# A change to a kernel

A Trainium2 kernel in raw Bass. Each change is traced through the code before it is run; then its result is given, and at the end why.

## The inputs

From the reference program:

~~~python
D_MODEL = 1024
BATCH = 1
SEQ = 256
DEPTH = 2
EPS = 1e-6
D_MIX = D_MODEL
LRU_WIDTH = D_MIX // 2
LRU_BLOCKS = 8
LRU_BLOCK_W = LRU_WIDTH // LRU_BLOCKS
LRU_C = 8.0
CONV_W = 4
N_HEADS = 8
QK_NOPE = 64
QK_ROPE = 32
V_HEAD = 64
Q_LORA = 256
KV_LORA = 128
ROPE_THETA = 10000.0
Q_BLOCK = 128
IN_SPLITS = (LRU_WIDTH, 2 * LRU_WIDTH, 2 * LRU_WIDTH + Q_LORA,
             2 * LRU_WIDTH + Q_LORA + KV_LORA)
IN_COLS = 2 * LRU_WIDTH + Q_LORA + KV_LORA + QK_ROPE
D_FF_DENSE = 2816
N_EXPERTS = 8
TOP_K = 2
D_FF_EXPERT = 1792
N_DENSE = (DEPTH + 1) // 2
N_MOE = DEPTH // 2
kernel_name = "hymba_rglru_mla_moe_trunk"
_drawn_inputs = setup_inputs
def setup_inputs(seed: int = 0) -> dict:
    key = jax.random.key(seed)
    ks = jax.random.split(key, 32)
    f32 = jnp.float32
    def nrm(k, shape, fan_in):
        return jax.random.normal(k, shape, f32) * (fan_in ** -0.5)
    def gain(k, shape):
        return 1.0 + 0.02 * jax.random.normal(k, shape, f32)
    def bias(k, shape):
        return 0.02 * jax.random.normal(k, shape, f32)
    u = jax.random.uniform(ks[10], (DEPTH, LRU_WIDTH), f32, minval=0.9, maxval=0.999)
    a0 = u ** (1.0 / LRU_C)
    lru_lambda = jnp.log(a0) - jnp.log1p(-a0)
    return {
        "x": jax.random.normal(ks[0], (BATCH, SEQ, D_MODEL), f32),
        "positions": jnp.broadcast_to(jnp.arange(SEQ, dtype=jnp.int32), (BATCH, SEQ)),
        "norm_mix": gain(ks[1], (DEPTH, D_MODEL)),
        "w_in": nrm(ks[2], (DEPTH, D_MODEL, IN_COLS), D_MODEL),
        "conv_w": nrm(ks[3], (DEPTH, CONV_W, LRU_WIDTH), CONV_W),
        "conv_b": bias(ks[4], (DEPTH, LRU_WIDTH)),
        "lru_wa": nrm(ks[5], (DEPTH, LRU_BLOCKS, LRU_BLOCK_W, LRU_BLOCK_W), LRU_BLOCK_W),
        "lru_ba": bias(ks[6], (DEPTH, LRU_BLOCKS, LRU_BLOCK_W)),
        "lru_wx": nrm(ks[7], (DEPTH, LRU_BLOCKS, LRU_BLOCK_W, LRU_BLOCK_W), LRU_BLOCK_W),
        "lru_bx": bias(ks[8], (DEPTH, LRU_BLOCKS, LRU_BLOCK_W)),
        "lru_lambda": lru_lambda,
        "q_norm": gain(ks[11], (DEPTH, Q_LORA)),
        "w_uq": nrm(ks[12], (DEPTH, Q_LORA, N_HEADS * (QK_NOPE + QK_ROPE)), Q_LORA),
        "kv_norm": gain(ks[13], (DEPTH, KV_LORA)),
        "w_ukv": nrm(ks[14], (DEPTH, KV_LORA, N_HEADS * (QK_NOPE + V_HEAD)), KV_LORA),
        "w_out": nrm(ks[15], (DEPTH, D_MIX, D_MODEL), D_MIX),
        "norm_ffn": gain(ks[16], (DEPTH, D_MODEL)),
        "dense_w_gate": nrm(ks[17], (N_DENSE, D_MODEL, D_FF_DENSE), D_MODEL),
        "dense_w_up": nrm(ks[18], (N_DENSE, D_MODEL, D_FF_DENSE), D_MODEL),
        "dense_w_down": nrm(ks[19], (N_DENSE, D_FF_DENSE, D_MODEL), D_FF_DENSE),
        "router_w": nrm(ks[20], (N_MOE, D_MODEL, N_EXPERTS), D_MODEL),
        "expert_w_gate": nrm(ks[21], (N_MOE, N_EXPERTS, D_MODEL, D_FF_EXPERT), D_MODEL),
        "expert_w_up": nrm(ks[22], (N_MOE, N_EXPERTS, D_MODEL, D_FF_EXPERT), D_MODEL),
        "expert_w_down": nrm(ks[23], (N_MOE, N_EXPERTS, D_FF_EXPERT, D_MODEL), D_FF_EXPERT),
        "norm_final": gain(ks[24], (D_MODEL,)),
    }
def setup_inputs(seed=0):
    import zlib
    import numpy as np
    out = dict(_drawn_inputs(seed))
    spreads = {}
    factors = {'lru_ba': 21.452, 'lru_bx': 8.0, 'q_norm': 5.045, 'kv_norm': 3.364, 'norm_final': 8.116}
    for name, (base, spread) in spreads.items():
        noise = np.random.default_rng([zlib.crc32(name.encode()), seed]).standard_normal(out[name].shape)
        drawn = base * np.exp(spread * noise) if base else spread * noise
        out[name] = __import__('jax').numpy.asarray(drawn.astype(out[name].dtype))
    for name, factor in factors.items():
        out[name] = (out[name] * factor).astype(out[name].dtype)
    return out
~~~

## The kernel

This version passes the check below. Parts that the changes do not touch are left out, as marked.

~~~python
import math
from contextlib import ExitStack
import numpy as np
# ... lines 4 to 10 stand in the diff
AX = mybir.AxisListType.X
EPS = 1e-6
CONV_W = 4
N_HEADS = 8
QK_NOPE, QK_ROPE, V_HEAD = 64, 32, 64
QK = QK_NOPE + QK_ROPE
HALF = QK_ROPE // 2
ROPE_THETA = 10000.0
TOP_K = 2
LRU_C = 8.0
RAW = 7
SPLIT = 3
# ... lines 23 to 28 stand in the diff
    DEPTH, D, IN_COLS = w_in.shape
    SEQ = x.shape[1]
    NB = SEQ // P
    KT = D // P
    LW = conv_w.shape[2]
    LT = LW // P
    QL, KVL = w_uq.shape[1], w_ukv.shape[1]
    CT = (QL + KVL) // P
    ZT = IN_COLS - 2 * LW
    E = expert_w_gate.shape[1]
    DENSE_UNITS = dense_w_gate.shape[2] // FW
    UNITS = expert_w_gate.shape[3] // FW
# ... lines 41 to 43 left out
    assert NB == 2 and DEPTH == 2 and KT == 8 and LT == 4 and UNITS == 7 and SEQ == 256
# ... lines 45 to 63 left out
    with ctx:
        def sb(name, shape, dt=F32):
            return ctx.enter_context(nc.sbuf_tensor(name, shape, dt))
        def sem(name):
            return ctx.enter_context(nc.semaphore(name))
# ... lines 69 to 71 left out
        xs = sb("xs", [P, NB, D])
        xn = sb("xn", [P, NB, D])
        act_hi = sb("act_hi", [P, KT, SEQ], F32R)
        act_lo = sb("act_lo", [P, KT, SEQ], F32R)
# ... lines 76 to 89 left out
        vv = sb("vv", [P, NB, N_HEADS, V_HEAD])
        cn = tr[:, 0:CT, :].rearrange("p t n -> p (t n)").rearrange("p (b n) -> p b n", b=NB)
        qcat = xn[:, :, 0:N_HEADS * QK].rearrange("p b (h d) -> p b h d", h=N_HEADS)
# ... lines 93 to 99 left out
        ident = sb("ident", [P, P])
        mask = sb("mask", [P, 3 * P])
        rows = yg[0:102, 3, 0:P]
        prm = sb("prm", [P, 102])
        lru_c = sb("lru_c", [P, 4, DEPTH * LT])
# ... lines 105 to 117 left out
        mhalf = sb("mhalf", [P, 4])
        mx = sb("mx", [P, 2, 2])
        nmx = sb("nmx", [P, 2, 2])
        rs = sb("rs", [P, 2, 2])
        ri = sb("ri", [P, 2, 2])
        grow = xc[:, :, :].rearrange("p t n -> p (t n)")
        sg = yg[:, 0:2, :]
        hid = yg[:, 2:4, :]
# ... lines 126 to 144 stand in the diff
        rw = gg[:, 3, 0:KT * E]
        rw_hi, rw_lo = (w[:, 0, 1, 0:KT * E] for w in (sm_hi, sm_lo))
        lg, top, topi, topf = (gg[:, 2, 16 * k:16 * k + 16].rearrange("p (b e) -> p b e", b=NB) for k in range(4))
        topi = topi.bitcast(U32)
        oh = gg[:, 2, 64:64 + 2 * NB * E].rearrange("p (k b e) -> p k b e", k=2, b=NB)
        pick = gg[:, 3, 64:80].rearrange("p (b e) -> p b e", b=NB)
        gates, place = (gg[:, 3, 80 + NB * JOBS * k:80 + NB * JOBS * (k + 1)].rearrange("p (b e) -> p b e", b=NB) for k in range(2))
        i8 = sb("i8", [P, E])
# ... lines 153 to 157 left out
        bank = [ctx.enter_context(nc.psum_tensor(f"bank{i}", [P, 512], F32)) for i in range(8)]
        landed = [sem(f"landed{i}") for i in range(RAW)]
        hi_made, lo_made = sem("hi_made"), sem("lo_made")
        used = sem("used")
        x_in = [sem(f"x_in{b}") for b in range(NB)]
        rows_in, pos_in, rw_in, wout_s = sem("rows_in"), sem("pos_in"), sem("rw_in"), sem("stored")
        bd_in, grow_in = sem("bd_in"), sem("grow_in")
        bd_zero, consts = sem("bd_zero"), sem("consts")
        prm_t, prm_r = sem("prm_t"), sem("prm_r")
        lam_e, lru_r = sem("lam_e"), sem("lru_r")
        angle_r, trig_r = sem("angle_r"), sem("trig_r")
        ss_r, rstd_r, xn_v = sem("ss_r"), sem("rstd_r"), sem("xn_v")
        nT, nT_hi, nT_lo = sem("nT"), sem("nT_hi"), sem("nT_lo")
        xl_r, yg_r = sem("xl_r"), sem("yg_r")
        zss_r, zrstd_r, cn_r, kr_r, kr_c = sem("zss_r"), sem("zrstd_r"), sem("cn_r"), sem("kr_r"), sem("kr_c")
        cT, cT_hi, cT_lo = sem("cT"), sem("cT_hi"), sem("cT_lo")
        q_c, q_r, k_r, v_r = sem("q_c"), sem("q_r"), sem("k_r"), sem("v_r")
        xc_r, gate_p, gate_t = sem("xc_r"), sem("gate_p"), sem("gate_t")
        decay_r, a_r = sem("decay_r"), sem("a_r")
        sq_r, gin_r, gth_r, gg_r, iw_r = sem("sq_r"), sem("gin_r"), sem("gth_r"), sem("gg_r"), sem("iw_r")
        lru_o, lru_lo = sem("lru_o"), sem("lru_lo")
        qkT_p, qkT_r, s_p, s_r, p_r, pn_r, pT_p, pT_r, o_p, o_hi, o_lo = (
            sem("qkT_p"), sem("qkT_r"), sem("s_p"), sem("s_r"), sem("p_r"), sem("pn_r"), sem("pT_p"),
            sem("pT_r"), sem("o_p"), sem("o_hi"), sem("o_lo"))
        mix_r, first_rows = sem("mix_r"), sem("first_rows")
# ... lines 183 to 191 stand in the diff
        out_r = sem("out_r")
        a_ch, v_ch, g_ch = sem("scalar_step"), sem("vector_step"), sem("pool_step")
        def stepper(eng, s):
            n = [0]
            def step(*ins):
                n[0] += 1
                ins[-1].then_inc(s, 1)
                eng.wait_ge(s, n[0])
# ... lines 200 to 210 left out
        def mix_sources(l):
# ... lines 212 to 216 left out
            yield w_ukv.shape[2], KVL // P, by_tile(w_ukv[l])
            for k in range(0, KT, 2):
                yield D, 2, wout[:, k:k + 2, :]
        def load_ffn(eng, order, first, gate, up, down, i=0, pairs=True):
            g, u = by_tile(gate), by_tile(up)
            d = down.rearrange("(s p j) n -> s j p n" if pairs else "(s j p) n -> s j p n", p=P, j=2)
            for c, (kind, s, k) in enumerate(order):
                r = raw[:, raw_slot(first, c), :]
                eng.wait_ge(lo_made, nth(first, c, i) - RAW + 1)
                if kind == "gu":
                    dst = r.rearrange("p (k w n) -> p k w n", k=4, w=2)
                    for w, src in enumerate((g, u)):
                        eng.dma_start(dst[:, :, w, :], src[:, 4 * k:4 * k + 4, s * FW:(s + 1) * FW]
                                      ).then_inc(landed[raw_slot(first, c)], 16)
                else:
                    for j in range(2):
                        h = slice(j * CHUNK // 2, (j + 1) * CHUNK // 2)
# ... lines 234 to 281 left out
        def act_dense_ops(act, gu_done):
# ... lines 283 to 285 left out
            def split(s):
                act.wait_ge(hid_r, s + 1)
                act.activation(two(sm_hi[:, s % SLOTS]), two(hid), ACT.Copy).then_inc(hT_hi, 1)
            return finish, split
        def vec_dense_ops(dve):
# ... lines 291 to 295 left out
            def split(s):
                dve.wait_ge(hT_hi, s + 1)
                dve.tensor_tensor(two(sm_lo[:, s % SLOTS]), two(hid), two(sm_hi[:, s % SLOTS]).bitcast(F32),
                                  ALU.subtract).then_inc(hT_lo, 1)
            return finish, split
        def act_unit_ops(act, u0, t0, gu_done):
# ... lines 302 to 304 left out
            def turned(s):
                act.wait_ge(hT_p, t0 + s + 1)
                act.activation(sm_hi[:, s % SLOTS, 0, :], bank[6 + s % 2][:, 0:FW], ACT.Copy).then_inc(hT_hi, 1)
            return finish, turned
        def vec_unit_ops(dve, u0):
# ... lines 310 to 312 left out
            def turned(s):
                dve.wait_ge(hT_hi, u0 + s + 1)
                dve.tensor_tensor(sm_lo[:, s % SLOTS, 0, :], bank[6 + s % 2][:, 0:FW],
                                  sm_hi[:, s % SLOTS, 0, :].bitcast(F32), ALU.subtract).then_inc(hT_lo, 1)
# ... lines 317 to 319 left out
        def _(sp):
            for b in range(NB):
                sp.dma_start(xs[:, b, :], x[0, b * P:(b + 1) * P, :]).then_inc(x_in[b], 16)
            def load_mix(l, c0, c1):
                first = FIRST["mix", l]
                for c, (wd, k, src) in tuple(enumerate(mix_sources(l)))[c0:c1]:
# ... lines 326 to 329 left out
                    for j in range(2):
                        ks, ns = ((slice(j * k // 2, (j + 1) * k // 2), slice(0, wd)) if k > 1 else
                                  (slice(0, 1), slice(j * wd // 2, (j + 1) * wd // 2)))
                        sp.dma_start(dst[:, ks, ns], src[:, ks, ns]).then_inc(landed[s], 16)
            def load_gates(l):
                for w, src in enumerate((lru_wa, lru_wx)):
# ... lines 336 to 340 left out
            for v in (norm_mix.rearrange("l (k p) -> (l k) p", p=P),
                      norm_ffn.rearrange("l (k p) -> (l k) p", p=P),
# ... lines 343 to 349 left out
                sp.dma_start(rows[r0:r0 + v.shape[0], :], v).then_inc(rows_in, 16)
                r0 += v.shape[0]
# ... lines 352 to 367 left out
            sp.wait_ge(jobs_r, 1)
# ... lines 369 to 373 left out
            for b in range(NB):
                sp.wait_ge(out_r, b + 1)
                sp.dma_start(out[0, b * P:(b + 1) * P, :], xn[:, b, :]).then_inc(wout_s, 16)
            sp.wait_ge(wout_s, 16 * NB)
        @block.gpsimd
        def _(pool):
# ... lines 380 to 382 left out
            for j in range(HALF):
                pool.memset(inv[:, j:j + 1], float(np.float32(1.0) / np.float32(ROPE_THETA) ** np.float32(j / HALF)))
            pool.memset(xl[:, :, 0:CONV_W - 1], 0.0)
            step(pool.memset(ident[:], 0.0))
            pool.affine_select(out=ident[:], in_=ident[:], compare_op=ALU.not_equal, fill=1.0, base=0,
# ... lines 388 to 392 left out
            pool.iota(i8[:], pattern=[[1, E]], base=0, channel_multiplier=0,
                      allow_small_or_imprecise_dtypes=True).then_inc(consts, 1)
            def rms(k):
                for b in range(NB):
                    pool.wait_ge(ss_r, NB * k + b + 1)
                    step(pool.tensor_scalar(mean[:, b:b + 1], ssq[:, b:b + 1], 1.0 / D, EPS, ALU.mult, ALU.add))
                    pool.tensor_tensor(rstd[:, b:b + 1], mean[:, b:b + 1], mhalf[:, 0:1], ALU.pow).then_inc(rstd_r, 1)
            for l in range(DEPTH):
                rms(2 * l)
                pool.wait_ge(zss_r, l + 1)
                for w, n in enumerate((QL, KVL)):
# ... lines 404 to 416 left out
                pool.wait_ge(xc_r, l + 1)
                step(pool.tensor_scalar(tb[:], tb[:], 1.0, 1.0, ALU.mult, ALU.add))
                pool.tensor_tensor(tb[:], tb[:], xc[:], ALU.mult).then_inc(iw_r, 1)
                pool.wait_ge(gth_r, l + 1)
                step(pool.tensor_scalar(gg[:], gg[:], 1.0, 1.0, ALU.mult, ALU.add))
                pool.tensor_tensor(gg[:], gg[:], yg[:], ALU.mult).then_inc(gg_r, 1)
                pool.wait_ge(lru_o, l + 1)
                step(pool.tensor_copy(act_hi[:, 0:LT, :], ts[:]))
# ... lines 425 to 431 stand in the diff
                    pool.memset(ones, 1.0)
# ... lines 433 to 446 stand in the diff
            step = stepper(act, a_ch)
            def hi(first, c, width=CHUNK, i=0):
                act.wait_ge(landed[raw_slot(first, c)], 32 * raw_turn(first, c, i))
                if isinstance(i, int) and i == 0 and first + c < SPLIT:
                    pass
                else:
                    act.wait_ge(used, nth(first, c, i) - SPLIT + 1)
                act.activation(w_hi[:, split_slot(first, c), 0:width], raw[:, raw_slot(first, c), 0:width],
                               ACT.Copy).then_inc(hi_made, 1)
            def squares(ready):
                for b in range(NB):
                    act.wait_ge(*ready(b))
                    act.activation(xn[:, b, :], xs[:, b, :], ACT.Square, accum_out=ssq[:, b:b + 1]).then_inc(ss_r, 1)
            def norm(k, ready):
                squares(ready)
            def norm_split(k, gain0):
                for j in range(4):
                    act.wait_ge(nT, 4 * k + j + 1)
                    for t in range(2):
                        kt = 2 * j + t
                        ins = act.activation(act_hi[:, kt, :], bank[4 - 4 * (k % 2) + j][:, t * SEQ:(t + 1) * SEQ], ACT.Copy,
                                             scale=prm[:, gain0 + kt:gain0 + kt + 1])
                    ins.then_inc(nT_hi, 1)
            for l in range(DEPTH):
# ... lines 471 to 479 left out
                norm_split(2 * l, l * KT)
                if l == 0:
                    hi(first, 1, 4 * ZT)
                    act.activation(lru_c[:, 0, :], prm[:, 88:96], ACT.Exp, scale=-1.0).then_inc(lam_e, 1)
# ... lines 484 to 496 left out
                for j in range(2):
                    ins = act.activation(xl[:, 2 * j:2 * j + 2, CONV_W - 1:],
                                         bank[4 + j][:].rearrange("p (t n) -> p t n", t=2), ACT.Copy)
                ins.then_inc(xl_r, 1)
                act.wait_ge(cT, l + 1)
                for t in range(CT):
                    g = 96 + 2 * l + t if t < QL // P else 100 + l
                    ins = act.activation(c_hi[:, t, :], bank[2 + t // 2][:, (t % 2) * SEQ:(t % 2 + 1) * SEQ], ACT.Copy,
                                         scale=prm[:, g:g + 1])
# ... lines 506 to 508 left out
                hi(first, 7, KVL // P * w_ukv.shape[2])
# ... lines 510 to 512 left out
                for t in range(LT):
                    c = l * LT + t
                    ins = act.activation(ta[:, t, :], bank[t // 2][:, (t % 2) * SEQ:(t % 2 + 1) * SEQ], ACT.Tanh,
                                         scale=0.5, bias=lru_c[:, 1, c:c + 1])
                step(ins)
                for t in range(LT):
                    c = l * LT + t
                    ins = act.activation(tr[:, t, :], ta[:, t, :], ACT.Tanh, scale=lru_c[:, 0, c:c + 1],
# ... lines 521 to 523 left out
                for j in range(2):
                    ins = act.activation(yg[:, 2 * j:2 * j + 2, :], bank[6 + j][:].rearrange("p (t n) -> p t n", t=2), ACT.Copy)
                ins.then_inc(yg_r, 1)
                act.wait_ge(gate_p, 2 * l + 2)
                for t in range(LT):
                    c = l * LT + t
                    ins = act.activation(tb[:, t, :], bank[2 + t // 2][:, (t % 2) * SEQ:(t % 2 + 1) * SEQ], ACT.Tanh,
                                         scale=0.5, bias=lru_c[:, 2, c:c + 1])
                ins.then_inc(gate_t, 1)
                act.wait_ge(decay_r, l + 1)
                act.activation(ts[:], tr[:], ACT.Sqrt, scale=-1.0).then_inc(sq_r, 1)
                def gelu():
                    act.wait_ge(gin_r, l + 1)
                    act.activation(gg[:], gg[:], ACT.Tanh, scale=math.sqrt(2.0 / math.pi)).then_inc(gth_r, 1)
                def recurrence():
                    for t in range(LT):
                        c = l * LT + t
                        ins = act.activation(ta[:, t, :], ta[:, t, :], ACT.Exp, scale=lru_c[:, 3, c:c + 1],
                                             bias=lru_c[:, 3, c:c + 1])
                    ins.then_inc(a_r, 1)
                def qk_turn(h):
# ... lines 545 to 548 left out
                    act.activation(qkT[:, h % 2, :], bank[h % 2][0:QK, :], ACT.Copy).then_inc(qkT_r, 1)
                def exps(h):
                    n = N_HEADS * l + h
                    act.wait_ge(s_r, n + 1)
                    for j, (c0, c1) in enumerate(((0, P), (P, 3 * P))):
                        ins = act.activation(pr[:, h % 2, c0:c1], pr[:, h % 2, c0:c1], ACT.Exp, scale=SCALE,
                                             bias=nmx[:, h % 2, j:j + 1], accum_out=rs[:, h % 2, j:j + 1])
                    ins.then_inc(p_r, 1)
                def p_turn(h):
# ... lines 558 to 561 left out
                    act.activation(pT[:, h % 2, :], bank[4 + h % 2][:, 0:3 * P], ACT.Copy).then_inc(pT_r, 1)
                def o_split(g):
                    act.wait_ge(o_p, N_HEADS * l + 4 * g + 4)
                    act.activation(act_hi[:, LT + 2 * g:LT + 2 * g + 2, :],
                                   bank[6 + g][:].rearrange("p (t n) -> p t n", t=2), ACT.Copy).then_inc(o_hi, 1)
# ... lines 567 to 582 left out
                hi(first, 11)
                f0 = EXPERT0 if l else FIRST["dense", 0]
                hi(f0, 0)
                hi(f0, 1)
                norm(2 * l + 1, lambda b: (mix_r, NB * l + b + 1))
                if l == 0:
                    norm_split(1, 16)
                    dense(act_dense_ops(act, lambda s: nth(f0, DENSE_ORDER.index(("gu", s, 1))) + 1), lambda c: hi(f0, c))
# ... lines 591 to 616 stand in the diff
                    act.activation(y_hi[:, 512 * k:512 * k + 512], bank[2 + k][:], ACT.Copy).then_inc(yg_hi, 1)
            def matrix(j):
                act.wait_ge(sT_p, j + 1)
                if not isinstance(j, int):
                    act.wait_ge(sc_p, j)
                act.activation(sel_t[:], bank[7][:, 0:NB * P].rearrange("p (b n) -> p b n", b=NB),
                               ACT.Copy).then_inc(sT_r, 1)
            def job(i, more):
# ... lines 625 to 633 left out
            act.wait_ge(jobs_r, 1)
# ... lines 635 to 641 left out
        def _(dve):
            step = stepper(dve, v_ch)
            def lo(first, c, width=CHUNK, i=0):
                s = split_slot(first, c)
                dve.wait_ge(hi_made, nth(first, c, i) + 1)
                dve.tensor_tensor(w_lo[:, s, 0:width], raw[:, raw_slot(first, c), 0:width],
                                  w_hi[:, s, 0:width].bitcast(F32), ALU.subtract).then_inc(lo_made, 1)
            def norm(k):
                for b in range(NB):
                    dve.wait_ge(rstd_r, NB * k + b + 1)
                    dve.tensor_scalar(xn[:, b, :], xs[:, b, :], rstd[:, b:b + 1], None, ALU.mult).then_inc(xn_v, 1)
            def norm_split(k, gain0):
                for j in range(4):
                    dve.wait_ge(nT_hi, 4 * k + j + 1)
                    for t in range(2):
                        kt = 2 * j + t
                        ins = dve.scalar_tensor_tensor(out=act_lo[:, kt, :], in0=bank[4 - 4 * (k % 2) + j][:, t * SEQ:(t + 1) * SEQ],
                                                       scalar=prm[:, gain0 + kt:gain0 + kt + 1],
                                                       in1=act_hi[:, kt, :].bitcast(F32), op0=ALU.mult, op1=ALU.subtract)
                    ins.then_inc(nT_lo, 1)
            dve.wait_ge(prm_t, 1)
            dve.tensor_copy(prm[:], bank[0][:, 0:102]).then_inc(prm_r, 1)
            def rope(dst, src, b, heads):
# ... lines 665 to 667 left out
                for j in range(2):
                    hs = slice(HALF * j, HALF * j + HALF)
# ... lines 670 to 672 left out
                dve.tensor_tensor(dst[:, :, 0:HALF], ra[:, :, 0:HALF], rb[:, :, HALF:], ALU.subtract)
                return dve.tensor_tensor(dst[:, :, HALF:], ra[:, :, HALF:], rb[:, :, 0:HALF], ALU.add)
            for l in range(DEPTH):
                first = FIRST["mix", l]
                norm(2 * l)
                if l == 0:
                    dve.wait_ge(pos_in, 16)
                    step(dve.tensor_copy(pos_f[:], pos_i[:]))
                    dve.wait_ge(consts, 1)
# ... lines 682 to 690 left out
                    c2 = float(np.float32(2 * math.pi - c1))
# ... lines 692 to 699 left out
                norm_split(2 * l, l * KT)
                if l == 0:
                    lo(first, 1, 4 * ZT)
                    dve.wait_ge(prm_r, 1)
                    dve.tensor_scalar(lru_c[:, 1:3, :], prm[:, 72:88].rearrange("p (w c) -> p w c", w=2), 0.5, None, ALU.mult)
# ... lines 705 to 722 left out
                def conv(j):
                    for t in range(LT):
                        w = 32 + (l * CONV_W + j) * LT + t
                        src = xl[:, t, j:j + SEQ]
                        if j == CONV_W - 1:
                            cb = 64 + l * LT + t
                            ins = dve.tensor_scalar(xc[:, t, :], src, prm[:, w:w + 1], prm[:, cb:cb + 1], ALU.mult, ALU.add)
                        else:
                            ins = dve.scalar_tensor_tensor(out=xc[:, t, :], in0=src, scalar=prm[:, w:w + 1], in1=xc[:, t, :],
# ... lines 732 to 740 left out
                for t in range(CT):
                    g = 96 + 2 * l + t if t < QL // P else 100 + l
                    ins = dve.scalar_tensor_tensor(out=c_lo[:, t, :], in0=bank[2 + t // 2][:, (t % 2) * SEQ:(t % 2 + 1) * SEQ],
                                                   scalar=prm[:, g:g + 1], in1=c_hi[:, t, :].bitcast(F32),
                                                   op0=ALU.mult, op1=ALU.subtract)
# ... lines 746 to 750 left out
                lo(first, 7, KVL // P * w_ukv.shape[2])
# ... lines 752 to 782 left out
                for part, made in ((0, k_r), (1, v_r)):
                    for b in range(NB):
                        for j in range(2):
                            src = bank[4 + 2 * j + b][:].rearrange("p (h d) -> p h d", h=4)
                            hs = slice(4 * j, 4 * j + 4)
# ... lines 788 to 792 left out
                def mask_max(h):
# ... lines 794 to 797 left out
                    for j, (c0, c1) in enumerate(((0, P), (P, 3 * P))):
# ... lines 799 to 802 left out
                def normalise(h):
# ... lines 804 to 806 left out
                    for j, (c0, c1) in enumerate(((0, P), (P, 3 * P))):
                        ins = dve.tensor_scalar(pr[:, h % 2, c0:c1], pr[:, h % 2, c0:c1], ri[:, h % 2, j:j + 1], None, ALU.mult)
                    ins.then_inc(pn_r, 1)
                def o_split(g):
                    dve.wait_ge(o_hi, 2 * l + g + 1)
                    a = slice(LT + 2 * g, LT + 2 * g + 2)
                    dve.tensor_tensor(act_lo[:, a, :], bank[6 + g][:].rearrange("p (t n) -> p t n", t=2),
                                      act_hi[:, a, :].bitcast(F32), ALU.subtract).then_inc(o_lo, 1)
# ... lines 815 to 839 left out
                if l == 0:
                    norm_split(1, 16)
                    dense(vec_dense_ops(dve), lambda c: lo(f0, c))
                    lo(FIRST["mix", 1], 0, 4 * ZT)
                    lo(FIRST["mix", 1], 1, 4 * ZT)
                    dve.wait_ge(first_rows, 2)
                    for b in range(NB):
                        if b:
                            dve.wait_ge(used, FIRST["mix", 1])
                        for j in range(2):
                            ins = dve.tensor_tensor(xs[:, b, 512 * j:512 * j + 512], xs[:, b, 512 * j:512 * j + 512], bank[2 * b + j][:], ALU.add)
# ... lines 851 to 856 stand in the diff
            dve.wait_ge(lg_p, 2)
            step(dve.tensor_copy(lg, bank[7][:, 0:NB * E].rearrange("p (b e) -> p b e", b=NB)))
            for b in range(NB):
                ins = dve.max(top[:, b, :], lg[:, b, :])
            step(ins)
            dve.tensor_tensor(dif[:].unsqueeze(2), top[:, :, 0:1], top[:, :, 1:2], ALU.subtract).then_inc(lg_r, 1)
            for b in range(NB):
                ins = dve.max_index(topi[:, b, :], top[:, b, :], lg[:, b, :])
            step(ins)
            step(dve.tensor_copy(topf, topi))
            for b in range(NB):
                for k in range(TOP_K):
# ... lines 869 to 877 stand in the diff
            step(dve.tensor_scalar(tw[:, 0, :], tw[:, 0, :], 0.5, 0.5, ALU.mult, ALU.add))
            for b in range(NB):
                ins = dve.tensor_scalar(gates[:, b, 0:E], oh[:, 0, b, :], tw[:, 0, b:b + 1], None, ALU.mult)
            step(ins)
            for b in range(NB):
                ins = dve.scalar_tensor_tensor(out=gates[:, b, 0:E], in0=oh[:, 1, b, :], scalar=tw[:, 1, b:b + 1], in1=gates[:, b, 0:E],
                                               op0=ALU.mult, op1=ALU.add)
            step(ins)
            dve.wait_ge(place_p, 1)
            over, upto = (jb[:, k, :] for k in range(2))
            dve.tensor_scalar(over, bank[7][:, NB * E:(NB + 1) * E], P + 0.5, None, ALU.is_gt).then_inc(sc_r, NB)
            step(dve.scalar_tensor_tensor(out=place[:, :, 0:E], in0=bank[7][:, 0:NB * E].rearrange("p (b e) -> p b e", b=NB),
                                          scalar=1.0, in1=pick, op0=ALU.add, op1=ALU.mult))
            step(dve.tensor_scalar(place[:, :, 0:E], place[:, :, 0:E], -1.0, None, ALU.add))
            def matrix(j):
                if not isinstance(j, int):
                    dve.wait_ge(sT_p, j)
                for b in range(NB):
                    ins = dve.tensor_copy(cur[:, 0, b:b + 1], place[:, b, bass.ds(j, 1)])
# ... lines 897 to 916 stand in the diff
                    w = slice(512 * k, 512 * k + 512)
                    dve.wait_ge(yg_hi, 2 * i + k + 1)
                    dve.tensor_tensor(y_lo[:, w], bank[2 + k][:], y_hi[:, w].bitcast(F32), ALU.subtract).then_inc(yg_lo, 1)
            def token_gates(i):
                for b in range(NB):
                    ins = dve.tensor_copy(cur[:, 1, b:b + 1], gates[:, b, bass.ds(i, 1)])
                ins.then_inc(gate_r, 1)
                dve.wait_ge(gate_r, i + 1)
            def add(i, b):
                dve.wait_ge(sc_p, i + 1)
                for j in range(2):
                    w = slice(512 * j, 512 * j + 512)
                    ins = dve.scalar_tensor_tensor(out=xs[:, b, w], in0=bank[2 * b + j][:], scalar=cur[:, 1, b:b + 1],
# ... lines 930 to 943 left out
            step(dve.tensor_tensor_scan(upto, over, over, 0.0, ALU.add, ALU.max))
            for j in range(MORE):
                ins = dve.scalar_tensor_tensor(out=hit[j], in0=upto, scalar=float(j + 1), in1=over, op0=ALU.is_equal, op1=ALU.mult)
# ... lines 947 to 952 left out
            dve.tensor_copy(jobs[:], jf[:]).then_inc(jobs_r, 1)
# ... lines 954 to 962 left out
            step(dve.tensor_scalar(place[:, :, E:E + MORE], place[:, :, E:E + MORE], -1.0, None, ALU.add))
            job_start(vec_unit_ops(dve, DENSE_U), lambda c: lo(EXPERT0, c) if c > 2 else None, lambda: None,
                      lambda: None, lambda: None)
            last = dve.value_load(jobs[0:1, 0:1], min_val=E - 1, max_val=E - 1 + MORE)
            with dve.Fori(0, last) as i:
                job(i, True)
            job(last, False)
# ... lines 970 to 976 stand in the diff
                                         op0=ALU.mult, op1=ALU.mult).then_inc(out_r, 1)
        @block.tensor
        def _(pe):
            def chunk(first, c, i=0):
                pe.wait_ge(lo_made, nth(first, c, i) + 1)
                return split_slot(first, c)
            def three(o, a_h, a_l, b_h, b_l, start, stop, **k):
# ... lines 984 to 986 left out
            def dense_gate_up(s):
                if s >= 2:
                    pe.wait_ge(hid_r, s - 1)
                for k in range(2):
                    c = DENSE_ORDER.index(("gu", s, k))
                    sl = chunk(FIRST["dense", 0], c)
                    for kk in range(4):
# ... lines 994 to 996 left out
                        for w in range(2):
                            for j in range(2):
                                o = bank[4 + 2 * (s % 2) + w][:, j * SEQ:(j + 1) * SEQ]
                                m = slice((2 * kk + w) * FW + j * P, (2 * kk + w) * FW + (j + 1) * P)
                                ins = three(o, w_hi[:, sl, m], w_lo[:, sl, m], act_hi[:, kt, :], act_lo[:, kt, :],
                                            start=(kt == 0 and j == 0), stop=(kt == KT - 1), skip_group_check=True)
                    ins.then_inc(used, 1)
            def dense_down(s):
                sl = chunk(FIRST["dense", 0], DENSE_ORDER.index(("down", s, 0)))
                pe.wait_ge(hT_lo, s + 1)
                for b in range(NB):
                    for j in range(2):
                        m = slice(b * P, (b + 1) * P)
                        for n in range(2):
                            w = slice(j * D + 512 * n, j * D + 512 * (n + 1))
# ... lines 1012 to 1017 left out
            def expert_products(u0, i):
                def gate_up(s):
                    if s != 1:
                        pe.wait_ge(hid_r, u0 + max(s - 1, 0))
                    for k in range(2):
                        sl = chunk(EXPERT0, EXPERT_ORDER.index(("gu", s, k)), i)
                        for kk in range(4):
                            kt = 4 * k + kk
                            n = slice(kk * 2 * FW, (kk + 1) * 2 * FW)
                            ins = three(bank[4 + s % 2][:], act_hi[:, kt, 0:P], act_lo[:, kt, 0:P], w_hi[:, sl, n], w_lo[:, sl, n],
                                        start=(kt == 0), stop=(kt == KT - 1))
                        ins.then_inc(used, 1)
                def turn(s):
# ... lines 1031 to 1034 left out
                    for j in range(2):
                        ins = pe.transpose(bank[6 + s % 2][:, j * P:(j + 1) * P], h[:, j, :], ident[:])
                    ins.then_inc(hT_p, 1)
                def down(s):
                    sl = chunk(EXPERT0, EXPERT_ORDER.index(("down", s, 0)), i)
                    pe.wait_ge(hT_lo, u0 + s + 1)
                    for j in range(2):
                        m = slice(j * P, (j + 1) * P)
                        for n in range(2):
                            w = slice(j * D + 512 * n, j * D + 512 * (n + 1))
# ... lines 1045 to 1049 left out
            def norm_turn(k):
                for b in range(NB):
                    pe.wait_ge(xn_v, NB * k + b + 1)
                    for kt in range(KT):
                        c = (kt % 2) * SEQ + b * P
                        ins = pe.transpose(bank[4 - 4 * (k % 2) + kt // 2][:, c:c + P], xn[:, b, kt * P:(kt + 1) * P], ident[:])
                        if b and kt % 2:
                            ins.then_inc(nT, 1)
            pe.wait_ge(consts, 1)
            pe.wait_ge(rows_in, 16 * 9)
            pe.transpose(bank[0][:, 0:102], rows, ident[0:102, 0:102]).then_inc(prm_t, 1)
            pe.wait_ge(prm_r, 1)
            for l in range(DEPTH):
                first = FIRST["mix", l]
                norm_turn(2 * l)
                for k in range(2):
# ... lines 1066 to 1068 left out
                    for kk in range(4):
# ... lines 1070 to 1072 left out
                        for b in range(NB):
                            m = slice(b * P, (b + 1) * P)
                            ins = three(bank[b][:, 0:ZT], act_hi[:, kt, m], act_lo[:, kt, m], wh[:, kk, :], wl[:, kk, :],
                                        start=(kt == 0), stop=(kt == KT - 1))
                    ins.then_inc(used, 1)
                def wide_product(chunks, banks):
                    for c, k in chunks:
# ... lines 1080 to 1082 left out
                        for kk in range(4):
                            kt = 4 * k + kk
                            for t in range(LT):
                                o = bank[banks + t // 2][:, (t % 2) * SEQ:(t % 2 + 1) * SEQ]
                                m = slice(t * P, (t + 1) * P)
                                ins = three(o, wh[:, kk, m], wl[:, kk, m], act_hi[:, kt, :], act_lo[:, kt, :],
                                            start=(kt == 0 and t % 2 == 0), stop=(kt == KT - 1), skip_group_check=True)
# ... lines 1090 to 1093 left out
                for t in range(CT):
                    for b in range(NB):
                        c = (t % 2) * SEQ + b * P
                        ins = pe.transpose(bank[2 + t // 2][:, c:c + P], cn[:, b, t * P:(t + 1) * P], ident[:])
# ... lines 1098 to 1105 left out
                for b in range(NB):
                    m = slice(b * P, (b + 1) * P)
                    for j in range(2):
                        n = slice(j * 4 * QK, (j + 1) * 4 * QK)
# ... lines 1110 to 1127 left out
                for b in range(NB):
                    m = slice(b * P, (b + 1) * P)
                    for j in range(2):
                        n = slice(j * 512, (j + 1) * 512)
# ... lines 1132 to 1134 left out
                def qk_turn(h):
# ... lines 1136 to 1138 left out
                    for b in range(NB):
                        pe.transpose(bank[h % 2][0:QK, b * P:(b + 1) * P], qcat[:, b, h, :], ident[:])
                    for b in range(NB):
                        ins = pe.transpose(bank[h % 2][0:QK, SEQ + b * P:SEQ + (b + 1) * P], kcat[:, b, h, :], ident[:])
# ... lines 1143 to 1151 left out
                def p_turn(h):
# ... lines 1153 to 1156 left out
                    for src, dst in ((0, 0), (P, P), (2 * P, 2 * P)):
                        ins = pe.transpose(bank[4 + h % 2][:, dst:dst + P], pr[:, h % 2, src:src + P], ident[:])
                    ins.then_inc(pT_p, 1)
                def values(h):
                    n = N_HEADS * l + h
                    pe.wait_ge(pT_r, n + 1)
                    r = slice((h % 2) * V_HEAD, (h % 2 + 1) * V_HEAD)
# ... lines 1164 to 1171 left out
                def out_product(c):
                    s = chunk(first, 8 + c)
                    for b in range(NB):
                        for kk in range(2):
                            kt = 2 * c + kk
                            for j in range(2):
                                m, n = slice(b * P, (b + 1) * P), slice(kk * D + 512 * j, kk * D + 512 * (j + 1))
                                ins = three(bank[2 * b + j][:], act_hi[:, kt, m], act_lo[:, kt, m], w_hi[:, s, n], w_lo[:, s, n],
                                            start=(kt == 0), stop=(kt == KT - 1))
# ... lines 1181 to 1212 left out
            pe.wait_ge(rw_r, 1)
            for kt in range(KT):
                if kt % 2 == 0:
                    pe.wait_ge(nT_lo, 4 * 3 + kt // 2 + 1)
                n = slice(kt * E, (kt + 1) * E)
                ins = three(bank[6][0:E, 0:SEQ], rw_hi[:, n], rw_lo[:, n], act_hi[:, kt, :], act_lo[:, kt, :],
                            start=(kt == 0), stop=(kt == KT - 1))
            ins.then_inc(lg_p, 1)
            pe.wait_ge(lgT_r, 1)
            for b in range(NB):
                ins = pe.transpose(bank[7][:, b * E:(b + 1) * E], lgT[:, b * P:(b + 1) * P], ident[0:E, 0:E])
            ins.then_inc(lg_p, 1)
            pe.wait_ge(pick_r, 1)
            pe.wait_ge(consts, 2)
            pe.matmul(bank[7][:, 0:E], before, pick[:, 0, :], start=True, stop=True)
            pe.matmul(bank[7][:, E:2 * E], before, pick[:, 1, :], start=True, stop=False)
            pe.matmul(bank[7][:, E:2 * E], ones, pick[:, 0, :], start=False, stop=True)
            for b in range(NB):
                ins = pe.matmul(bank[7][:, 2 * E:3 * E], ones, pick[:, b, :], start=(b == 0), stop=(b == NB - 1))
            ins.then_inc(place_p, 1)
            def products(j):
                return expert_products(DENSE_U + UNITS * j, j)
# ... lines 1235 to 1248 stand in the diff
                for j in range(2):
                    pe.wait_ge(yg_lo, 2 * i + j + 1)
                    w = slice(512 * j, 512 * (j + 1))
                    for b in range(NB):
                        pe.matmul(bank[2 * b + j][:], sel_t[:, b, :], y_lo[:, w], start=True, stop=False)
                        ins = pe.matmul(bank[2 * b + j][:], sel_t[:, b, :], y_hi[:, w], start=False, stop=True)
                ins.then_inc(sc_p, 1)
            def job_begin(j):
                gate_up, turn, down = products(j)
                pe.wait_ge(xT_lo, j + 1)
# ... lines 1259 to 1265 stand in the diff
                gate_up, turn, down = products(i)
                for s in range(2, UNITS):
                    gate_up(s)
                    if s == 2:
                        pe.wait_ge(sT_r, i + 1)
                    turn(s - 1)
                    if s == 2:
                        pe.wait_ge(sc_r, NB * i + 1)
                    down(s - 2)
                if more:
                    gather(i + 1)
                turn(UNITS - 1)
                down(UNITS - 2)
                down(UNITS - 1)
                if more:
                    job_begin(i + 1)
                scatter(i)
            gather(0)
            job_begin(0)
            pe.wait_ge(jobs_r, 1)
            last = pe.value_load(jobs[0:1, 0:1], min_val=E - 1, max_val=E - 1 + MORE)
            with pe.Fori(0, last) as i:
                job(i, True)
            job(last, False)
_INS = ['x', 'positions', 'norm_mix', 'w_in', 'conv_w', 'conv_b', 'lru_wa', 'lru_ba', 'lru_wx', 'lru_bx',
        'lru_lambda', 'q_norm', 'w_uq', 'kv_norm', 'w_ukv', 'w_out', 'norm_ffn', 'dense_w_gate',
        'dense_w_up', 'dense_w_down', 'router_w', 'expert_w_gate', 'expert_w_up', 'expert_w_down',
        'norm_final']
def kernel(**inputs):
# ... lines 1295 to 1298 left out
    for name in _INS:
        a = np.ascontiguousarray(inputs[name])
        arrays[f"in_{name}"] = a
        args.append(nc.dram_tensor(f"in_{name}", a.shape, mybir.dt.from_np(a.dtype), kind="ExternalInput").ap())
    out = nc.dram_tensor("out_x", inputs["x"].shape, F32, kind="ExternalOutput").ap()
    trunk(nc, *args, out)
    return _run(nc, [arrays], core_ids=[0]).results[0]["out_x"]
~~~

## The check

Each version is built for the chip and then run in the instruction-level simulator with its race detector on. The run must end, and the outputs must be finite and agree with the reference within bounds. A version can fail by a data race, a semaphore race, a deadlock, NaN or inf, wrong values, a read of memory that it has not written, or a refusal by the build. The simulator fills memory that was never written with NaN and refuses most reads of bytes that still belong to an earlier tile. The race detector takes semaphore waits and drains, with what follows from them, as order. Queue order serves between TensorE's matmuls and transposes, except in the row-tile case below; on another engine it does not order a compute instruction's write after an earlier compute instruction's read, whatever the distance. It also counts as data races, when nothing orders them, two engines on one PSUM bank and 32-partition quadrant, reads included; two matmuls from different row tiles of one tiling mode into one bank and quadrant; and two Pool instructions in which different Q7 cores both read or both write the same 16 partitions, the cores being counted from each operand's start partition. A wait on an engine's compute instruction covers its earlier compute instructions. Most reads of SBUF or PSUM bytes last written under another tensor's name are refused, padding included.

## Change 1, to the kernel above

~~~diff
--- before.py
+++ after.py
@@ -4,7 +4,7 @@
 import concourse.bass as bass
 from concourse import mybir
 P = 128
-BF16 = mybir.dt.bfloat16
+F16 = mybir.dt.float16
 F32, F32R, I32, U32 = mybir.dt.float32, mybir.dt.float32r, mybir.dt.int32, mybir.dt.uint32
 ALU = mybir.AluOpType
 ACT = mybir.ActivationFunctionType
@@ -23,6 +23,7 @@
 CHUNK = 2048
 FW = 256
 MASKED = -1e30
+LIFT = 4096.0
 def trunk(nc, x, positions, norm_mix, w_in, conv_w, conv_b, lru_wa, lru_ba, lru_wx, lru_bx,
           lru_lambda, q_norm, w_uq, kv_norm, w_ukv, w_out, norm_ffn, dense_w_gate, dense_w_up,
           dense_w_down, router_w, expert_w_gate, expert_w_up, expert_w_down, norm_final, out):
@@ -126,19 +127,20 @@
         expert_at = [mixer_base]
         def over(name, shape, dt=F32R):
             at = (expert_at[0] + 31) // 32 * 32
-            expert_at[0] = at + (2 if dt == BF16 else 4) * int(np.prod(shape[1:]))
+            expert_at[0] = at + (2 if dt == F16 else 4) * int(np.prod(shape[1:]))
             assert expert_at[0] <= mixer_end
             return nc.alloc_sbuf_tensor_at(name, shape, dt, offset=at)
         y_hi, y_lo = over("y_hi", [P, D]), over("y_lo", [P, D])
         sel_t = over("sel_t", [P, NB, P])
-        xg = [over(f"xg{k}", [P, NB, D], BF16) for k in range(3)]
-        sel = over("sel", [P, NB, P], BF16)
-        xgain = over("xgain", [P, NB, D], F32)
+        xg = [over(f"xg{k}", [P, NB, D], F16) for k in range(2)]
+        sel = over("sel", [P, NB, P], F16)
+        sel_low = over("sel_low", [P, NB, P], F16)
+        left = over("left", [P, NB, D], F32)
         wide = over("wide", [P, 2, MORE, NB, E], F32)
         lgT = nc.alloc_sbuf_tensor_at("lgT", [E, SEQ], F32, offset=(expert_at[0] + 31) // 32 * 32)
         expert_at[0] = (expert_at[0] + 31) // 32 * 32 + 4 * SEQ
         cur = over("cur", [P, 2, NB], F32)
-        ident_b = over("ident_b", [P, P], BF16)
+        ident_h = over("ident_h", [P, P], F16)
         before = gg[:, 0, 0:P]
         ones = gg[:, 0, P:2 * P]
         slot = gg[:, 1, 0:P]
@@ -183,9 +185,9 @@
         sg_r, hid_r, hT_p, hT_hi, hT_lo = (
             sem("sg_r"), sem("hid_r"), sem("hT_p"), sem("hT_hi"), sem("hT_lo"))
         y_r = sem("y_r")
-        rw_h, rw_r, lg_p, lg_r, tw_r, pick_r, place_p, jobs_r, xg_r, lgT_r = (
+        rw_h, rw_r, lg_p, lg_r, tw_r, pick_r, place_p, jobs_r, lgT_r = (
             sem("rw_h"), sem("rw_r"), sem("lg_p"), sem("lg_r"), sem("tw_r"), sem("pick_r"),
-            sem("place_p"), sem("jobs_r"), sem("xg_r"), sem("lgT_r"))
+            sem("place_p"), sem("jobs_r"), sem("lgT_r"))
         sel_r, xT_p, xT_hi, xT_lo, sT_p, sT_r, yg_hi, yg_lo, sc_p, sc_r, xg_a, xg_v, cur_r, gate_r = (
             sem("sel_r"), sem("xT_p"), sem("xT_hi"), sem("xT_lo"), sem("sT_p"), sem("sT_r"),
             sem("yg_hi"), sem("yg_lo"), sem("sc_p"), sem("sc_r"), sem("xg_a"), sem("xg_v"), sem("cur_r"), sem("gate_r"))
@@ -425,7 +427,8 @@
                 pool.tensor_tensor(act_lo[:, 0:LT, :], ts[:], act_hi[:, 0:LT, :].bitcast(F32), ALU.subtract).then_inc(lru_lo, 1)
                 if l == DEPTH - 1:
                     pool.dma_start(rw.rearrange("p (k e) -> p k e", k=KT), router_w[0].rearrange("(k p) e -> p k e", p=P)).then_inc(rw_in, 16)
-                    pool.dma_start(grow, norm_ffn[1].partition_broadcast(P)).then_inc(grow_in, 16)
+                    pool.tensor_copy(ident_h[:], ident[:])
+                    pool.dma_start(grow, norm_final.partition_broadcast(P)).then_inc(grow_in, 16)
                     step(pool.memset(before, 1.0))
                     pool.affine_select(out=before, in_=before, compare_op=ALU.is_gt, fill=0.0, base=0,
                                        pattern=[[1, P]], channel_multiplier=-1)
@@ -433,14 +436,6 @@
                     pool.iota(slot, pattern=[[1, P]], base=0, channel_multiplier=0,
                               allow_small_or_imprecise_dtypes=True).then_inc(consts, 1)
                 rms(2 * l + 1)
-            pool.wait_ge(grow_in, 16)
-            for b in range(NB):
-                pool.wait_ge(xn_v, NB * (2 * DEPTH - 1) + b + 1)
-                if b == 0:
-                    pool.tensor_copy(ident_b[:], ident[:])
-                pool.tensor_tensor(xgain[:, b, :], xn[:, b, :], grow, ALU.mult).then_inc(xg_r, 1)
-            pool.wait_ge(xg_r, NB)
-            pool.dma_start(grow, norm_final.partition_broadcast(P)).then_inc(grow_in, 16)
             rms(2 * DEPTH)
         @block.scalar
         def _(act):
@@ -591,26 +586,26 @@
                 else:
                     act.wait_ge(rw_in, 16)
                     act.activation(rw_hi, rw, ACT.Copy).then_inc(rw_h, 1)
+                    for b in range(NB):
+                        act.wait_ge(xn_v, NB * 3 + b + 1)
+                        act.activation(xg[0][:, b, :], xn[:, b, :], ACT.Copy).then_inc(xg_a, 1)
                     norm_split(3, 24)
                     hi(EXPERT0, 2)
                     act.wait_ge(lg_r, 1)
                     act.activation(tw[:, 0, :], dif[:], ACT.Tanh, scale=0.5).then_inc(tw_r, 1)
-                    for k in range(2):
-                        for b in range(NB):
-                            if k:
-                                act.wait_ge(xg_v, b + 1)
-                            else:
-                                act.wait_ge(xg_r, b + 1)
-                            act.activation(xg[k][:, b, :], xgain[:, b, :], ACT.Copy).then_inc(xg_a, 1)
+                    for b in range(NB):
+                        act.wait_ge(xg_v, b + 1)
+                        act.activation(xg[1][:, b, :], left[:, b, :], ACT.Copy, scale=LIFT).then_inc(xg_a, 1)
             def unit_ops(j):
                 return act_unit_ops(act, DENSE_U + UNITS * j, UNITS * j,
                                     lambda s: nth(EXPERT0, EXPERT_ORDER.index(("gu", s, 1)), j) + 1)
             def gathered(j):
                 act.wait_ge(xT_p, j + 1)
-                for k in range(2):
-                    ins = act.activation(act_hi[:, 4 * k:4 * k + 4, 0:P],
-                                         bank[k][:].rearrange("p (k n) -> p k n", k=4), ACT.Copy)
-                ins.then_inc(xT_hi, 1)
+                for kt in range(KT):
+                    ins = act.activation(act_hi[:, kt, 0:P], bank[kt // 4][:, (kt % 4) * P:(kt % 4 + 1) * P], ACT.Copy,
+                                         scale=prm[:, 24 + kt:25 + kt])
+                    if kt % 4 == 3:
+                        ins.then_inc(xT_hi, 1)
             def outputs(i):
                 act.wait_ge(used, nth(EXPERT0, PER_JOB, i))
                 for k in range(2):
@@ -851,6 +846,9 @@
                         ins.then_inc(y_r, 1)
             dve.wait_ge(rw_h, 1)
             dve.tensor_tensor(rw_lo, rw, rw_hi.bitcast(F32), ALU.subtract).then_inc(rw_r, 1)
+            for b in range(NB):
+                dve.wait_ge(xg_a, b + 1)
+                dve.tensor_tensor(left[:, b, :], xn[:, b, :], xg[0][:, b, :], ALU.subtract).then_inc(xg_v, 1)
             norm_split(3, 24)
             dve.wait_ge(lg_p, 1)
             dve.tensor_copy(lgT[:], bank[6][0:E, 0:SEQ]).then_inc(lgT_r, 1)
@@ -869,9 +867,6 @@
                     ins = dve.tensor_scalar(oh[:, k, b, :], i8[:], topf[:, b, k:k + 1], None, ALU.is_equal)
             step(ins)
             dve.tensor_tensor(pick, oh[:, 0], oh[:, 1], ALU.add).then_inc(pick_r, 1)
-            for b in range(NB):
-                dve.wait_ge(xg_a, b + 1)
-                dve.tensor_tensor(xgain[:, b, :], xgain[:, b, :], xg[0][:, b, :], ALU.subtract).then_inc(xg_v, 1)
             dve.wait_ge(tw_r, 1)
             dve.tensor_scalar(tw[:, 1, :], tw[:, 0, :], -0.5, 0.5, ALU.mult, ALU.add).then_inc(tw_r, 1)
             dve.wait_ge(tw_r, 2)
@@ -897,20 +892,19 @@
                 ins.then_inc(cur_r, 1)
                 dve.wait_ge(cur_r, j + 1)
                 for b in range(NB):
-                    ins = dve.tensor_scalar(sel[:, b, :], slot, cur[:, 0, b:b + 1], None, ALU.is_equal)
+                    dve.tensor_scalar(sel[:, b, :], slot, cur[:, 0, b:b + 1], None, ALU.is_equal)
+                    ins = dve.tensor_scalar(sel_low[:, b, :], slot, cur[:, 0, b:b + 1], 1.0 / LIFT, ALU.is_equal, ALU.mult)
                 ins.then_inc(sel_r, 1)
             dve.wait_ge(consts, 2)
             matrix(0)
-            for b in range(NB):
-                dve.wait_ge(xg_a, NB + b + 1)
-                dve.tensor_tensor(xg[2][:, b, :], xgain[:, b, :], xg[1][:, b, :], ALU.subtract).then_inc(xg_v, 1)
             lo(EXPERT0, 2)
             def gathered(j):
-                dve.wait_ge(xT_hi, j + 1)
-                for k in range(2):
-                    a = slice(4 * k, 4 * k + 4)
-                    ins = dve.tensor_tensor(act_lo[:, a, 0:P], bank[k][:].rearrange("p (k n) -> p k n", k=4),
-                                            act_hi[:, a, 0:P].bitcast(F32), ALU.subtract)
+                for kt in range(KT):
+                    if kt % 4 == 0:
+                        dve.wait_ge(xT_hi, 2 * j + kt // 4 + 1)
+                    ins = dve.scalar_tensor_tensor(out=act_lo[:, kt, 0:P], in0=bank[kt // 4][:, (kt % 4) * P:(kt % 4 + 1) * P],
+                                                   scalar=prm[:, 24 + kt:25 + kt], in1=act_hi[:, kt, 0:P].bitcast(F32),
+                                                   op0=ALU.mult, op1=ALU.subtract)
                 ins.then_inc(xT_lo, 1)
             def outputs(i):
                 for k in range(2):
@@ -970,7 +964,7 @@
             outputs_and_gates(last)
             for b in range(NB):
                 add(last, b)
-            dve.wait_ge(grow_in, 32)
+            dve.wait_ge(grow_in, 16)
             for b in range(NB):
                 dve.wait_ge(rstd_r, NB * 2 * DEPTH + b + 1)
                 dve.scalar_tensor_tensor(out=xn[:, b, :], in0=xs[:, b, :], scalar=rstd[:, b:b + 1], in1=grow,
@@ -1235,14 +1229,14 @@
             def gather(j):
                 pe.wait_ge(sel_r, j + 1)
                 pe.wait_ge(sc_r, NB * j if not isinstance(j, int) else NB)
-                for k in range(3):
+                for k, s in enumerate((sel, sel_low)):
                     if isinstance(j, int):
-                        pe.wait_ge(*((xg_a, NB), (xg_a, 2 * NB), (xg_v, 2 * NB))[k])
+                        pe.wait_ge(xg_a, NB * (k + 1))
                     for kt in range(KT):
                         f = slice(kt * P, (kt + 1) * P)
                         for b in range(NB):
-                            ins = pe.matmul(bank[kt // 4][:, (kt % 4) * P:(kt % 4 + 1) * P], xg[k][:, b, f], sel[:, b, :],
-                                            start=(k == 0 and b == 0 and kt % 4 == 0), stop=(k == 2 and b == NB - 1),
+                            ins = pe.matmul(bank[kt // 4][:, (kt % 4) * P:(kt % 4 + 1) * P], xg[k][:, b, f], s[:, b, :],
+                                            start=(k == 0 and b == 0 and kt % 4 == 0), stop=(k == 1 and b == NB - 1),
                                             skip_group_check=True)
                 ins.then_inc(xT_p, 1)
             def scatter(i):
@@ -1259,7 +1253,7 @@
                 gate_up(0)
                 gate_up(1)
                 for b in range(NB):
-                    ins = pe.matmul(bank[7][:, b * P:(b + 1) * P], sel[:, b, :], ident_b[:], start=True, stop=True)
+                    ins = pe.matmul(bank[7][:, b * P:(b + 1) * P], sel[:, b, :], ident_h[:], start=True, stop=True)
                 ins.then_inc(sT_p, 1)
                 turn(0)
             def job(i, more):
~~~

### Trace

1. The hunks, in order.
 - The half type becomes `F16`, and `LIFT = 4096.0` is added.
 - In the `over` region, `xg` drops from three tiles to two, `sel_low` and `left` are new, `xgain` goes, and `ident_b` becomes `ident_h`.
 - The semaphore `xg_r` goes.
 - Pool: `ident_h` is copied inside the layer loop, `grow` loads `norm_final` there, and the `xgain` block goes.
 - Scalar: `xg[0]` is copied from `xn`, `xg[1]` from `left` times LIFT. `gathered` applies the gain and increments `xT_hi` twice.
 - Vector: `left` is made before `norm_split(3, 24)`, `sel_low` joins `matrix`, `gathered` uses `prm`, and the `grow_in` wait becomes 16.
 - PE: `gather` makes two passes, and the turn of `sel` uses `ident_h`.

2. Numerics. `xg[0]` is fp16 of `xn`; the remainder is at most about 2^-11 of it, so times 4096 it is about twice `xn`, far inside fp16. `sel_low` holds 1/4096 = 2^-12, exact in fp16. The two passes rebuild about 22 bits. The gain now comes after the gather: columns 24 to 31 of `prm`, the same columns that `norm_split(3, 24)` uses. Selection and a gain per feature commute, so the value agrees.

3. Does the chain `xg_a`/`xg_v` lock? Scalar makes `rw_h`, waits `xn_v` for 7 and 8, and raises `xg_a` to 1 and 2. Vector waits `rw_h`, then `xg_a` 1 and 2, and raises `xg_v` to 1 and 2. Scalar meanwhile is in `norm_split(3)`, which needs only `nT` from PE. Vector's `norm_split(3)` waits `nT_hi`. Later Scalar waits `lg_r`, which Vector gives after PE's logits, then `xg_v` 1 and 2, already there, and `xg_a` reaches 3 and 4. PE's `gather(0)` waits `xg_a` 2 and then 4. Nothing circles, provided Vector's norm lies ahead of its `rw_h` wait; that line is left out, but the removed Pool code needed the same `xn_v` values 7 and 8.

4. Is `xn` overwritten too soon? The final `squares` on Scalar writes `xn`. Vector's reads for `left` are covered by `xg_v` 2, which Scalar awaits before `xg[1]`. Scalar's own earlier reads were covered when Vector awaited `xg_a` 2 and answered with `xg_v`. PE's transposes precede `nT`, also awaited. Closed.

5. `xT_hi` counts. Job 0: increments at kt = 3 and 7 give 1 and 2; Vector waits 2*0+0+1 = 1 and 2. Job 3: 7 and 8, waits 7 and 8. A job in the loop uses `2 * j + kt // 4 + 1` with a register expression, like `NB * j` in `gather`. Bank 0 is read by Vector only after Scalar left it for bank 1, and bank 1 after value 2j+2, so the collision of two engines on one bank, which the Trainium skill's PSUM page describes, does not arise.

6. `gather` bits: `start` is set only at k = 0, b = 0, kt % 4 == 0, so each bank's first matmul clears the bits and the other columns overwrite. The second pass adds. The last `sel_low` write bears `sel_r`; the earlier `sel` and `sel_low` writes are covered by it. For later jobs Vector waits `sT_p` ≥ j, which follows both gather passes on PE, so the rewrite of `sel` and `sel_low` is ordered.

7. `grow`: its alias `xc` was loaded at this point before as well, with `norm_ffn[1]`. Now one DMA raises `grow_in` to 16 and Vector waits 16 at the end. The removed second load took its `xg_r` wait with it, and no printed reader remains. Closed.

8. `ident_h`: who orders its write? The line `pool.tensor_copy(ident_h[:], ident[:])` stands after `pool.wait_ge(lru_o, l + 1)` in layer 1. Its reader, PE, waited `consts` 2 before the placement matmuls; the `iota` increment comes later on Pool, so the read is ordered and the fp16 bytes are written under that name.

9. What lay in those bytes before? `over` allocates from `mixer_base` to `mixer_end`, on top of mixer buffers. The old `ident_b` copy waited `xn_v` 7, that is, after the second norm of layer 1 and so after all attention. The new copy waits `xc_r`, `gth_r` and `lru_o`, of the recurrent branch, and no longer `xn_v`. Does `lru_o` imply that attention has ended? `recurrence` and `gelu` are separate functions beside `qk_turn`, `exps` and `p_turn`, and Pool's product from `lru_o` supplies `act_hi[:, 0:LT]`, while attention fills `act_hi[:, LT:]` through `o_hi`. No printed wait on Pool names `o_p`, `pT_p`, `pn_r` or `mix_r`.

10. Where is `ident_h`? Bytes: `y_hi` and `y_lo` 8192, `sel_t` 1024, `xg` 8192, `sel` and `sel_low` 1024, `left` 8192, together 26624; then `wide` 128*MORE, `lgT` 1024, `cur` 16 rounded to 32. It starts near 27680 + 128*MORE and takes 256 bytes. The layout of the mixer region is left out. The recurrent temporaries (`ta`, `tb`, `tr`, `ts`, 4096 bytes each, and `xl`, 4144) would fill about 20 KiB if all are in it, so an offset near 28 KiB may fall on attention data such as `vv` (4096 bytes) or the key tiles. On such bytes, PE accesses run unordered against the Pool write. If the bytes are those of a finished recurrent buffer, the write is harmless, except on `ts`, which Pool's preceding unawaited `tensor_tensor` reads.

11. Other first writes in the region, `xg[0]` and `left`, come after `xn_v` 7, which follows `mix_r` and all attention, so only `ident_h` is early. Operands: Pool touches SBUF only, and Vector's new `scalar_tensor_tensor` has one PSUM tensor and one SBUF tensor. Both are legal.

12. Weighing. The arithmetic, counts and banks close. The exposed place is the `ident_h` copy, which lost its `xn_v` wait and writes shared mixer bytes while attention of layer 1 may still use them. The exact overlap rests on left-out lines, so the fault is likely rather than certain; if met, it is reported as an unordered pair of accesses. The forecast is a data race.

Verdict before the run: it fails with a data race (chance of passing: 42 in 100).

### Result

The version read memory that it had not written, or went out of bounds.

~~~text
RuntimeError: Attempt to read data for sbuf tensor vv (id: 24) accessed memory that's potentially conflicting with
  - ident_h_60 (line 132, 
~~~

## Trying a fix

Steps 9 and 10 found this fault, though step 12 forecast a race report. The message, cut after `ident_h_60 (line 132, `, refuses a read of `vv` (id 24) whose bytes `ident_h` already claims. The copy has to follow layer 1's attention and still reach PE through a wait; Vector just before `matrix(0)` supplies both.

~~~diff
--- before.py
+++ after.py
@@ -428,5 +428,4 @@
                 if l == DEPTH - 1:
                     pool.dma_start(rw.rearrange("p (k e) -> p k e", k=KT), router_w[0].rearrange("(k p) e -> p k e", p=P)).then_inc(rw_in, 16)
-                    pool.tensor_copy(ident_h[:], ident[:])
                     pool.dma_start(grow, norm_final.partition_broadcast(P)).then_inc(grow_in, 16)
                     step(pool.memset(before, 1.0))
@@ -897,4 +896,5 @@
                 ins.then_inc(sel_r, 1)
             dve.wait_ge(consts, 2)
+            dve.tensor_copy(ident_h[:], ident[:])
             matrix(0)
             lo(EXPERT0, 2)
~~~

Vector reaches the copy after PE's placement matmuls, hence after every read of `vv`. PE reads `ident_h` after `sel_r` 1, whose increment on Vector covers the earlier copy. `ident` was awaited through `consts`. No count and no byte total changes. The remaining risk is a fault hidden behind the refused read, such as an early write of `left` over left-out layout or the values of the two fp16 passes; both look sound, so passing is likely. Chance of passing: 86 in 100.

The patched version passed the check.

The run confirms that the moved copy meets the check; the patched version was not run on a chip. The patch cures the fault. It moves the copy from Pool to Vector, ahead of `matrix(0)`. That the PE is the reader, behind "hence after every read of `vv`", rests on left-out lines. Vector's loop that writes `left` would be another place.

## Why change 1 failed

The deciding rule is the check's own: most reads of bytes last written under another tensor's name are refused. `over(...)` lays its tensors on mixer memory by `alloc_sbuf_tensor_at`, each under its own name, so after a write there most reads of the same bytes under the mixer tensor's name are refused.

Before the change the like copy, to `ident_b`, stood after `pool.wait_ge(xn_v, NB * (2 * DEPTH - 1) + b + 1)`, which is 7 for `b == 0`. The change put the copy to `ident_h` after `pool.wait_ge(lru_o, l + 1)` instead, and no printed wait on Pool before it names a step of layer 1's attention. The message names the two tensors that met, `vv` and `ident_h`.

By the code a chip is exposed too: nothing printed orders the write after the attention reads, and values overwritten before them would be identity bits. A chip was not run.

The trace in hindsight. Steps 8 to 10 reached the cause: the early copy, the lost wait and `vv` as a possible victim. Step 12 went wrong in the class: "if met, it is reported as an unordered pair of accesses". It never applied the check's printed rule on bytes last written under another name. Once Pool's copy lands before a `vv` read, that read itself is refused. The missing wait allows exactly that order, and the read needs no race report to fail.

Steps 5 and 6, on the `xT_hi` counts and on the cover that the last write of `matrix` gives to earlier ones, agree with the passing run. The patched version leans on the same cover for `ident_h`.

To carry over. When a first write into an overlaid buffer moves earlier, check that waits put it after the last read and the last write of every buffer beneath. Under this check, a later read under the old name may be refused as stale memory before any race is reported.
